# Rework of peer_gates: batched one-hot building, weighting moved to GpSimd, all eight PSUM banks in rotation

A Trainium2 kernel in raw Bass, reviewed for correctness before it was run.

## The reference

~~~python
import math
import jax, jax.numpy as jnp
from jax import lax
import numpy as np
D_MODEL = 1024
BATCH = 1
SEQ = 512
DEPTH = 2
N_A_LAYERS = DEPTH // 2
N_B_LAYERS = DEPTH - N_A_LAYERS
DEEPNORM_ALPHA = (2 * DEPTH) ** 0.25
DEEPNORM_BETA = (8 * DEPTH) ** -0.25
LN_EPS = 1e-5
RMS_EPS = 1e-6
GDN_HEADS = 8
GDN_DK = 128
GDN_DV = 128
GDN_CONV = 4
GDN_CHUNK = 64
GDN_QK = GDN_HEADS * GDN_DK
GDN_V = GDN_HEADS * GDN_DV
GDN_IN = 2 * GDN_QK + 2 * GDN_V + 2 * GDN_HEADS
MLA_HEADS = 16
MLA_NOPE = 64
MLA_ROPE = 32
MLA_V = 64
MLA_KV_RANK = 256
MLA_Q_RANK = 384
MLA_QBLOCK = 128
ROPE_THETA = 10000.0
PEER_HEADS = 8
PEER_NKEYS = 128
PEER_N = PEER_NKEYS * PEER_NKEYS
PEER_DQ = 256
PEER_DHALF = PEER_DQ // 2
PEER_TOPK = 16
PEER_TOKEN_BLOCK = 512
kernel_name = 'yoco_gdn_mla_peer_deepnorm'
def layer_norm(x, g, b):
    xf = x.astype(jnp.float32)
    mu = xf.mean(-1, keepdims=True)
    var = jnp.square(xf - mu).mean(-1, keepdims=True)
    return ((xf - mu) * lax.rsqrt(var + LN_EPS) * g.astype(jnp.float32) + b.astype(jnp.float32)).astype(x.dtype)
def rms_norm(x, g):
    xf = x.astype(jnp.float32)
    return (xf * lax.rsqrt(jnp.mean(xf * xf, -1, keepdims=True) + RMS_EPS) * g.astype(jnp.float32)).astype(x.dtype)
def l2_normalize(x):
    xf = x.astype(jnp.float32)
    return xf * lax.rsqrt(jnp.sum(xf * xf, -1, keepdims=True) + RMS_EPS)
def rope(x, positions):
    half = MLA_ROPE // 2
    inv_freq = ROPE_THETA ** (-jnp.arange(half, dtype=jnp.float32) / half)
    ang = positions.astype(jnp.float32)[..., None] * inv_freq
    ang = ang.reshape(ang.shape[:2] + (1,) * (x.ndim - 3) + (half,))
    cos, sin = jnp.cos(ang), jnp.sin(ang)
    xf = x.astype(jnp.float32)
    x1, x2 = xf[..., :half], xf[..., half:]
    return jnp.concatenate([x1 * cos - x2 * sin, x2 * cos + x1 * sin], -1).astype(x.dtype)
def causal_depthwise_conv(x, w):
    c = x.shape[-1]
    return lax.conv_general_dilated(x, w[:, None, :].astype(x.dtype), window_strides=(1,),
                                    padding=[(GDN_CONV - 1, 0)],
                                    dimension_numbers=('NWC', 'WIO', 'NWC'),
                                    feature_group_count=c)
def chunk_gated_delta_rule(q, k, v, g, beta):
    b, s, h, dk = q.shape
    dv = v.shape[-1]
    c = GDN_CHUNK
    n = s // c
    def to_chunks(t):
        t = t.reshape((b, n, c, h) + t.shape[3:])
        return jnp.moveaxis(t, (1, 3), (0, 2))
    q = to_chunks(q * dk ** -0.5)
    k = to_chunks(k)
    v = to_chunks(v)
    beta = to_chunks(beta)
    g = jnp.cumsum(to_chunks(g), axis=-1)
    tril = jnp.tril(jnp.ones((c, c), bool))
    strict = jnp.tril(jnp.ones((c, c), bool), -1)
    gdiff = jnp.where(tril, g[..., :, None] - g[..., None, :], 0.0)
    decay = jnp.where(tril, jnp.exp(gdiff), 0.0)
    k_beta = k * beta[..., None]
    lower = jnp.where(strict, jnp.einsum('nbhcd,nbhed->nbhce', k_beta, k) * decay, 0.0)
    rhs = jnp.concatenate([v * beta[..., None], k_beta * jnp.exp(g)[..., None]], -1)
    sol = lax.linalg.triangular_solve(lower, rhs, left_side=True, lower=True, unit_diagonal=True)
    u, w = sol[..., :dv], sol[..., dv:]
    def step(state, inp):
        q_i, k_i, u_i, w_i, g_i, decay_i = inp
        v_new = u_i - jnp.einsum('bhcd,bhde->bhce', w_i, state)
        attn = jnp.einsum('bhcd,bhed->bhce', q_i, k_i) * decay_i
        o = (jnp.einsum('bhcd,bhde->bhce', q_i * jnp.exp(g_i)[..., None], state)
             + jnp.einsum('bhce,bhef->bhcf', attn, v_new))
        g_last = g_i[..., -1:]
        state = (state * jnp.exp(g_last)[..., None]
                 + jnp.einsum('bhcd,bhce->bhde', k_i * jnp.exp(g_last - g_i)[..., None], v_new))
        return state, o
    state0 = jnp.zeros((b, h, dk, dv), jnp.float32)
    _, o = lax.scan(step, state0, (q, k, u, w, g, decay))
    return jnp.moveaxis(o, (0, 2), (1, 3)).reshape(b, s, h, dv)
def gated_deltanet(h, w_in, conv_w, a_log, dt_bias, norm_g, w_out):
    b, s, _ = h.shape
    proj = h @ w_in
    qkv, z, b_logit, a_logit = jnp.split(
        proj, [2 * GDN_QK + GDN_V, 2 * GDN_QK + 2 * GDN_V, 2 * GDN_QK + 2 * GDN_V + GDN_HEADS], -1)
    qkv = jax.nn.silu(causal_depthwise_conv(qkv, conv_w))
    q, k, v = jnp.split(qkv, [GDN_QK, 2 * GDN_QK], -1)
    q = l2_normalize(q.reshape(b, s, GDN_HEADS, GDN_DK))
    k = l2_normalize(k.reshape(b, s, GDN_HEADS, GDN_DK))
    v = v.reshape(b, s, GDN_HEADS, GDN_DV).astype(jnp.float32)
    beta = jax.nn.sigmoid(b_logit.astype(jnp.float32))
    g = -jnp.exp(a_log.astype(jnp.float32)) * jax.nn.softplus(a_logit.astype(jnp.float32) + dt_bias.astype(jnp.float32))
    o = chunk_gated_delta_rule(q, k, v, g, beta)
    o = rms_norm(o, norm_g) * jax.nn.silu(z.reshape(b, s, GDN_HEADS, GDN_DV).astype(jnp.float32))
    return o.reshape(b, s, GDN_V).astype(h.dtype) @ w_out
def mla_shared_kv(h, positions, w_kv_a, kv_norm_g, w_uk, w_uv):
    b, s, _ = h.shape
    kv = h @ w_kv_a
    c_kv = rms_norm(kv[..., :MLA_KV_RANK], kv_norm_g)
    k_rope = rope(kv[..., MLA_KV_RANK:], positions)
    k_nope = (c_kv @ w_uk).reshape(b, s, MLA_HEADS, MLA_NOPE)
    v = (c_kv @ w_uv).reshape(b, s, MLA_HEADS, MLA_V)
    return k_nope, k_rope, v
def mla_attention(h, positions, k_nope, k_rope, v, w_qa, q_norm_g, w_qb, w_out):
    b, s, _ = h.shape
    q = (rms_norm(h @ w_qa, q_norm_g) @ w_qb).reshape(b, s, MLA_HEADS, MLA_NOPE + MLA_ROPE)
    q_nope = q[..., :MLA_NOPE]
    q_rope = rope(q[..., MLA_NOPE:], positions)
    nb = s // MLA_QBLOCK
    scale = (MLA_NOPE + MLA_ROPE) ** -0.5
    key_pos = jnp.arange(s)
    def blocks(t):
        return jnp.moveaxis(t.reshape((b, nb, MLA_QBLOCK) + t.shape[2:]), 1, 0)
    def attend(inp):
        qn, qr, blk = inp
        sc = (jnp.einsum('bqhd,bkhd->bhqk', qn, k_nope, preferred_element_type=jnp.float32)
              + jnp.einsum('bqhr,bkr->bhqk', qr, k_rope, preferred_element_type=jnp.float32))
        qpos = blk * MLA_QBLOCK + jnp.arange(MLA_QBLOCK)
        sc = jnp.where(key_pos[None, :] <= qpos[:, None], sc * scale, -jnp.inf)
        p = jax.nn.softmax(sc, -1).astype(v.dtype)
        return jnp.einsum('bhqk,bkhd->bqhd', p, v)
    o = lax.map(attend, (blocks(q_nope), blocks(q_rope), jnp.arange(nb)))
    o = jnp.moveaxis(o, 0, 1).reshape(b, s, MLA_HEADS * MLA_V)
    return o @ w_out
def peer(h, w_q, sub_keys, u_tab, v_tab):
    b, s, d = h.shape
    t = b * s
    tb = math.gcd(t, PEER_TOKEN_BLOCK)
    xs = h.reshape(t // tb, tb, d)
    def block(xb):
        q = (xb @ w_q).reshape(tb, PEER_HEADS, 2, PEER_DHALF)
        sc = jnp.einsum('thpd,hpnd->thpn', q, sub_keys, preferred_element_type=jnp.float32)
        top_s, top_i = lax.top_k(sc, PEER_TOPK)
        cand_s = top_s[:, :, 0, :, None] + top_s[:, :, 1, None, :]
        cand_id = top_i[:, :, 0, :, None] * PEER_NKEYS + top_i[:, :, 1, None, :]
        best_s, best_j = lax.top_k(cand_s.reshape(tb, PEER_HEADS, PEER_TOPK * PEER_TOPK), PEER_TOPK)
        ids = jnp.take_along_axis(cand_id.reshape(tb, PEER_HEADS, PEER_TOPK * PEER_TOPK), best_j, -1)
        gate = jax.nn.softmax(best_s, -1).reshape(tb, PEER_HEADS * PEER_TOPK)
        ids = ids.reshape(tb, PEER_HEADS * PEER_TOPK)
        hid = jnp.einsum('td,ted->te', xb, u_tab[ids], preferred_element_type=jnp.float32)
        act = (gate * jax.nn.gelu(hid, approximate=False)).astype(xb.dtype)
        return jnp.einsum('te,ted->td', act, v_tab[ids])
    return lax.map(block, xs).reshape(b, s, d)
def setup_inputs(seed: int = 0) -> dict:
    key = jax.random.key(seed)
    ks = jax.random.split(key, 32)
    f32 = jnp.float32
    def dense(k, shape, fan_in, scale=1.0):
        return jax.random.normal(k, shape, f32) * (scale * fan_in ** -0.5)
    def gain(k, shape):
        return 1.0 + 0.02 * jax.random.normal(k, shape, f32)
    x = jax.random.normal(ks[0], (BATCH, SEQ, D_MODEL), f32)
    offset = jax.random.randint(ks[1], (BATCH, 1), 0, 4096, dtype=jnp.int32)
    positions = offset + jnp.arange(SEQ, dtype=jnp.int32)[None, :]
    a_w_in = jnp.concatenate([
        dense(ks[2], (N_A_LAYERS, D_MODEL, 2 * GDN_QK), D_MODEL),
        dense(ks[3], (N_A_LAYERS, D_MODEL, GDN_V), D_MODEL, DEEPNORM_BETA),
        dense(ks[4], (N_A_LAYERS, D_MODEL, GDN_V + 2 * GDN_HEADS), D_MODEL),
    ], -1)
    a_conv_w = dense(ks[5], (N_A_LAYERS, GDN_CONV, 2 * GDN_QK + GDN_V), GDN_CONV)
    a_a_log = jnp.log(jax.random.uniform(ks[6], (N_A_LAYERS, GDN_HEADS), f32, 1.0, 16.0))
    dt = jnp.exp(jax.random.uniform(ks[7], (N_A_LAYERS, GDN_HEADS), f32, math.log(1e-3), math.log(1e-1)))
    a_dt_bias = jnp.log(jnp.expm1(dt))
    a_norm_g = gain(ks[8], (N_A_LAYERS, GDN_DV))
    a_w_out = dense(ks[9], (N_A_LAYERS, GDN_V, D_MODEL), GDN_V, DEEPNORM_BETA)
    kv_w_a = dense(ks[10], (D_MODEL, MLA_KV_RANK + MLA_ROPE), D_MODEL)
    kv_norm_g = gain(ks[11], (MLA_KV_RANK,))
    kv_w_uk = dense(ks[12], (MLA_KV_RANK, MLA_HEADS * MLA_NOPE), MLA_KV_RANK)
    kv_w_uv = dense(ks[13], (MLA_KV_RANK, MLA_HEADS * MLA_V), MLA_KV_RANK, DEEPNORM_BETA)
    b_w_qa = dense(ks[14], (N_B_LAYERS, D_MODEL, MLA_Q_RANK), D_MODEL)
    b_q_norm_g = gain(ks[15], (N_B_LAYERS, MLA_Q_RANK))
    b_w_qb = dense(ks[16], (N_B_LAYERS, MLA_Q_RANK, MLA_HEADS * (MLA_NOPE + MLA_ROPE)), MLA_Q_RANK)
    b_w_out = dense(ks[17], (N_B_LAYERS, MLA_HEADS * MLA_V, D_MODEL), MLA_HEADS * MLA_V, DEEPNORM_BETA)
    peer_w_q = dense(ks[18], (DEPTH, D_MODEL, PEER_HEADS * PEER_DQ), D_MODEL)
    peer_sub_keys = dense(ks[19], (DEPTH, PEER_HEADS, 2, PEER_NKEYS, PEER_DHALF), PEER_DHALF)
    peer_u = dense(ks[20], (DEPTH, PEER_N, D_MODEL), D_MODEL)
    peer_v = jax.random.normal(ks[21], (DEPTH, PEER_N, D_MODEL), f32) * DEEPNORM_BETA
    ln_g = gain(ks[22], (DEPTH, 2, D_MODEL))
    ln_b = 0.02 * jax.random.normal(ks[23], (DEPTH, 2, D_MODEL), f32)
    return {'x': x, 'positions': positions,
            'a_w_in': a_w_in, 'a_conv_w': a_conv_w, 'a_a_log': a_a_log, 'a_dt_bias': a_dt_bias,
            'a_norm_g': a_norm_g, 'a_w_out': a_w_out,
            'kv_w_a': kv_w_a, 'kv_norm_g': kv_norm_g, 'kv_w_uk': kv_w_uk, 'kv_w_uv': kv_w_uv,
            'b_w_qa': b_w_qa, 'b_q_norm_g': b_q_norm_g, 'b_w_qb': b_w_qb, 'b_w_out': b_w_out,
            'peer_w_q': peer_w_q, 'peer_sub_keys': peer_sub_keys, 'peer_u': peer_u, 'peer_v': peer_v,
            'ln_g': ln_g, 'ln_b': ln_b}
def reference(x, positions, a_w_in, a_conv_w, a_a_log, a_dt_bias, a_norm_g, a_w_out,
              kv_w_a, kv_norm_g, kv_w_uk, kv_w_uv, b_w_qa, b_q_norm_g, b_w_qb, b_w_out,
              peer_w_q, peer_sub_keys, peer_u, peer_v, ln_g, ln_b):
    h = x
    k_nope = k_rope = v_shared = None
    for layer in range(DEPTH):
        if layer < N_A_LAYERS:
            i = layer
            mix = gated_deltanet(h, a_w_in[i], a_conv_w[i], a_a_log[i], a_dt_bias[i], a_norm_g[i], a_w_out[i])
        else:
            if layer == N_A_LAYERS:
                k_nope, k_rope, v_shared = mla_shared_kv(h, positions, kv_w_a, kv_norm_g, kv_w_uk, kv_w_uv)
            j = layer - N_A_LAYERS
            mix = mla_attention(h, positions, k_nope, k_rope, v_shared, b_w_qa[j], b_q_norm_g[j], b_w_qb[j], b_w_out[j])
        h = layer_norm(DEEPNORM_ALPHA * h + mix, ln_g[layer, 0], ln_b[layer, 0])
        h = layer_norm(DEEPNORM_ALPHA * h + peer(h, peer_w_q[layer], peer_sub_keys[layer], peer_u[layer], peer_v[layer]),
                       ln_g[layer, 1], ln_b[layer, 1])
    return h
_drawn_inputs = setup_inputs
def setup_inputs(seed=0):
    import zlib
    import numpy as np
    out = dict(_drawn_inputs(seed))
    spreads = {}
    factors = {'kv_norm_g': 8.0, 'b_q_norm_g': 8.0}
    for name, (base, spread) in spreads.items():
        noise = np.random.default_rng([zlib.crc32(name.encode()), seed]).standard_normal(out[name].shape)
        drawn = base * np.exp(spread * noise) if base else spread * noise
        out[name] = __import__('jax').numpy.asarray(drawn.astype(out[name].dtype))
    for name, factor in factors.items():
        out[name] = (out[name] * factor).astype(out[name].dtype)
    return out
~~~

## The kernel before

This version passed the check below.

Parts that the change does not touch are left out, as marked.

~~~python
import math
from contextlib import ExitStack
import concourse.bass as bass
import concourse.mybir as mybir
F32 = mybir.dt.float32
F32R = mybir.dt.float32r
U32 = mybir.dt.uint32
I32 = mybir.dt.int32
ALU = mybir.AluOpType
ACT = mybir.ActivationFunctionType
AX = mybir.AxisListType
P = 128
SEQ = 512
TT = SEQ // P
D = 1024
KC = D // P
BANK = 512
HALVES = D // BANK
DEPTH = 2
ALPHA = (2 * DEPTH) ** 0.25
LN_EPS = 1e-5
RMS_EPS = 1e-6
HEADS = 8
NKEYS = 128
TOPK = 16
SETS = 2 * HEADS
NEG = -3.0e38
class Chain:
    def __init__(self, eng, sem, before=0, alone=None):
        self.eng, self.sem, self.before, self.count, self.alone = eng, sem, before, 0, alone
    def link(self, ins):
# ... lines 32 to 41 left out
class Stage:
# ... lines 43 to 52 left out
    def sb(self, name, shape, dt=F32):
        return self.ctx.enter_context(self.nc.sbuf_tensor(f"{self.name}_{name}", shape, dt))
    def ps(self, name, shape, dt=F32):
        return self.ctx.enter_context(self.nc.psum_tensor(f"{self.name}_{name}", shape, dt))
    def sem(self, name):
        self.sems.append(self.nc.alloc_semaphore(name=f"{self.name}_{name}"))
# ... lines 59 to 61 left out
def make_constants(nc, c):
    with Stage(nc, "const") as s:
        zeroed, made, itoa, copied = s.sem("zeroed"), s.sem("made"), s.sem("iota"), s.sem("copied")
        iota_i = s.sb("iota_i", [P, P], I32)
        with s.block() as block:
            @block.gpsimd
            def _(pool):
                nc.gpsimd.memset(c["ident"][:], 0.0).then_inc(zeroed, 1)
                nc.gpsimd.memset(c["ones"][:], 1.0).then_inc(zeroed, 1)
                nc.gpsimd.iota(iota_i[:], pattern=[[1, P]], base=0, channel_multiplier=0).then_inc(itoa, 1)
                pool.wait_ge(zeroed, 2)
                nc.gpsimd.affine_select(out=c["ident"][:], in_=c["ident"][:], compare_op=ALU.not_equal, fill=1.0,
                                        base=0, pattern=[[-1, P]], channel_multiplier=1).then_inc(made, 1)
# ... lines 75 to 80 left out
                nc.gpsimd.affine_select(out=c["block16"][:].rearrange("p (b j) -> p b j", j=16),
                                        in_=c["ones"][:].rearrange("p (b j) -> p b j", j=16),
                                        compare_op=ALU.is_ge, fill=0.0,
                                        base=0, pattern=[[-16, P // 16], [0, 16]], channel_multiplier=1).then_inc(made, 1)
                pool.wait_ge(made, 5)
                nc.gpsimd.affine_select(out=c["block16"][:].rearrange("p (b j) -> p b j", j=16),
                                        in_=c["block16"][:].rearrange("p (b j) -> p b j", j=16),
# ... lines 88 to 90 left out
            def _(dve):
                dve.wait_ge(itoa, 1)
                nc.vector.tensor_copy(c["iota"][:], iota_i[:]).then_inc(copied, 1)
                dve.wait_ge(made, 6)
                dve.wait_ge(copied, 1)
def transpose_tokens(nc, c, h, hT):
    with Stage(nc, f"t{nc.next_id()}") as s:
        flipped, taken = s.sem("flipped"), s.sem("taken")
        bank = [s.ps(f"bank{i}", [P, BANK]) for i in range(2)]
        with s.block() as block:
            @block.tensor
            def _(pe):
                for k in range(KC):
                    if k >= 2:
                        pe.wait_ge(taken, k - 1)
                    for t in range(TT):
                        last = nc.tensor.transpose(bank[k % 2][:, t * P:(t + 1) * P], h[:, t, k * P:(k + 1) * P],
                                                   c["ident"][:])
                    last.then_inc(flipped, 1)
            @block.vector
            def _(dve):
                for k in range(KC):
                    dve.wait_ge(flipped, k + 1)
                    nc.vector.tensor_copy(hT[:, k, :], bank[k % 2][:]).then_inc(taken, 1)
                dve.wait_ge(taken, KC)
def peer_select(nc, c, name, hT, w_q, sub_keys, giT):
    SLABS = SETS * P // BANK
    PER = BANK // P
    with Stage(nc, name) as s:
# ... lines 120 to 122 left out
        qT = [s.sb(f"qT{i}", [P, SEQ]) for i in range(2)]
        masked = s.sb("masked", [P, TT, NKEYS])
        best = s.sb("best", [P, TT, TOPK])
        besti = s.sb("besti", [P, TT, TOPK], U32)
# ... lines 127 to 135 left out
        numt = s.sb("numt", [P, SETS, TOPK])
        hot = s.sb("hot", [P, HEADS, TOPK * TOPK])
        mass = s.sb("mass", [P, HEADS])
        picks = s.sb("picks", [P, 3, HEADS * TOPK])
# ... lines 140 to 142 left out
        chain, passed = s.sem("chain"), s.sem("passed")
        logits, expd, picked, turned, done = s.sem("logits"), s.sem("expd"), s.sem("picked"), s.sem("turned"), s.sem("done")
        qps = [s.ps(f"qps{i}", [P, SEQ]) for i in range(2)]
        sps = [s.ps(f"sps{i}", [P, TT, NKEYS]) for i in range(2)]
        tps = s.ps("tps", [P, 4, P])
        gps = s.ps("gps", [P, 3, P])
        wq_v = w_q.rearrange("(k p) (s n) -> s p k n", p=P, n=BANK)
        ROUND1 = 2 * PER
        with s.block() as block:
            @block.sync
            def _(sp):
                sp.dma_start(keys[:], sub_keys.rearrange("h p n d -> n (h p) d")).then_inc(load_k, 16)
                with sp.Fori(0, SLABS // 2) as i:
                    for b in range(2):
                        sp.wait_ge(projected, i * ROUND1 + 1)
                        sp.dma_start(wslab[b][:], wq_v[bass.ds(2 * i + b, 1)]).then_inc(load_w[b], 16)
            @block.tensor
            def _(pe):
# ... lines 161 to 168 left out
                pe.wait_ge(ktaken, SETS // 4)
                with pe.Fori(0, SLABS // 2) as i:
                    def score(n):
                        pe.wait_ge(qready, i * ROUND1 + n + 1)
                        pe.wait_ge(ranked, i * ROUND1 + n + 1)
                        for t in range(TT):
                            last = nc.tensor.matmul(sps[n % 2][:, t, :], qT[n % 2][:, t * P:(t + 1) * P],
                                                    keysT[:, bass.ds(i * ROUND1 + n, 1), :], start=True, stop=True)
                        last.then_inc(scored, 1)
                    for b in range(2):
# ... lines 179 to 187 left out
                    score(ROUND1 - 1)
                with pe.Fori(0, TT) as i:
                    pe.wait_ge(picked, i + 1)
                    for j in range(3):
# ... lines 192 to 194 left out
            def _(act):
                for q in range(SETS // 4):
                    act.wait_ge(kflip, q + 1)
                    nc.scalar.copy(keysT[:, 4 * q:4 * q + 4, :], tps[:]).then_inc(ktaken, 1)
                with act.Fori(0, SLABS // 2) as i:
                    for n in range(ROUND1):
                        act.wait_ge(projected, i * ROUND1 + n + 2)
                        if n >= 2:
                            act.wait_ge(scored, i * ROUND1 + n - 1)
                        nc.scalar.copy(qT[n % 2][:], qps[n % 2][:]).then_inc(qready, 1)
                with act.Fori(0, TT) as i:
                    act.wait_ge(logits, i + 1)
                    nc.scalar.activation(picks[:, 0, :], picks[:, 0, :], ACT.Exp).then_inc(expd, 1)
            @block.vector
            def _(dve):
                nc.vector.memset(mass[:], 0.0).then_inc(ranked, 2)
                PER_SET = 5
                with dve.Fori(0, SLABS // 2) as i:
                    ch = Chain(dve, chain, i * (ROUND1 * PER_SET), passed)
                    for n in range(ROUND1):
                        sc, e = sps[n % 2], i * ROUND1 + n
                        dve.wait_ge(scored, e + 1)
                        dve.sem_inc(passed, 1)
                        for t in range(TT):
                            last = nc.vector.max(best[:, t, 0:8], sc[:, t, :])
# ... lines 220 to 234 left out
                PER_TILE = 18
                with dve.Fori(0, TT) as i:
                    ch = Chain(dve, chain, SETS * PER_SET + i * PER_TILE, passed)
                    nc.vector.tensor_copy(valt[:].unsqueeze(2), val[:, :, bass.ds(i, 1), :])
# ... lines 239 to 241 left out
                    cand4 = cand[:].rearrange("p h (a b) -> p h a b", a=TOPK)
                    hot4 = hot[:].rearrange("p h (a b) -> p h a b", a=TOPK)
                    for hh in range(HEADS):
                        last = nc.vector.tensor_tensor(cand4[:, hh],
                                                       v4[:, hh, 0].unsqueeze(2).broadcast_to([P, TOPK, TOPK]),
                                                       v4[:, hh, 1].unsqueeze(1).broadcast_to([P, TOPK, TOPK]), ALU.add)
                    ch.link(last)
                    for hh in range(HEADS):
                        last = nc.vector.max(top[:, hh, 0:8], cand[:, hh, :])
                    ch.link(last)
                    for hh in range(HEADS):
                        nc.vector.max_index(topi[:, hh, 0:8], top[:, hh, 0:8], cand[:, hh, :])
                        last = nc.vector.match_replace(candm[:, hh, :], top[:, hh, 0:8], cand[:, hh, :], NEG)
                    ch.link(last)
                    for hh in range(HEADS):
                        last = nc.vector.max(top[:, hh, 8:16], candm[:, hh, :])
                    ch.link(last)
                    for hh in range(HEADS):
                        last = nc.vector.max_index(topi[:, hh, 8:16], top[:, hh, 8:16], candm[:, hh, :])
                    ch.link(last)
                    g3 = picks[:, 0, :].rearrange("p (h k) -> p h k", k=TOPK)
                    last = nc.vector.tensor_tensor(g3, top[:], top[:, :, 0:1].broadcast_to([P, HEADS, TOPK]), ALU.subtract)
                    last.then_inc(logits, 1)
                    for side, (op, k) in enumerate(((ALU.logical_shift_right, 4), (ALU.bitwise_and, 15))):
                        ch.link(nc.vector.tensor_scalar(digit[:], topi[:].rearrange("p h k -> p (h k)"), k, None, op))
                        ch.link(nc.vector.tensor_copy(digitf[:], digit[:]))
                        ch.link(nc.vector.tensor_tensor(hot[:].rearrange("p h (k a) -> p (h k) a", a=TOPK),
                                                        digitf[:].unsqueeze(2).broadcast_to([P, HEADS * TOPK, TOPK]),
                                                        c["iota"][:, 0:TOPK].unsqueeze(1).broadcast_to([P, HEADS * TOPK, TOPK]),
                                                        ALU.is_equal))
                        for hh in range(HEADS):
                            last = nc.vector.tensor_tensor(hot4[:, hh], hot4[:, hh],
                                                           n4[:, hh, side].unsqueeze(1).broadcast_to([P, TOPK, TOPK]), ALU.mult)
                        ch.link(last)
                        ch.link(nc.vector.tensor_reduce(picks[:, 1 + side, :], hot[:].rearrange("p h (k a) -> p (h k) a", a=TOPK),
                                                        axis=AX.X, op=ALU.add))
                    dve.wait_ge(expd, i + 1)
                    ch.link(nc.vector.tensor_reduce(mass[:], g3, axis=AX.X, op=ALU.add))
                    ch.link(nc.vector.reciprocal(mass[:], mass[:]))
                    last = nc.vector.tensor_tensor(g3, g3, mass[:].unsqueeze(2).broadcast_to([P, HEADS, TOPK]), ALU.mult)
                    last.then_inc(picked, 1)
                    dve.wait_ge(turned, i + 1)
                    nc.vector.tensor_copy(giT[:, :, bass.ds(i * P, P)], gps[:]).then_inc(done, 1)
                    dve.wait_ge(done, i + 1)
                    ch.end(PER_TILE)
def peer_gates(nc, c, name, giT, gates):
    RING = 8
    ROUNDS = P // RING
    with Stage(nc, name) as s:
        first = [s.sb(f"first{i}", [P, NKEYS]) for i in range(RING)]
        second = [s.sb(f"second{i}", [P, NKEYS]) for i in range(RING)]
        grid = [s.sb(f"grid{i}", [P, NKEYS, P]) for i in range(2)]
        raised = s.sb("raised", [P, 1])
        bank = [s.ps(f"bank{i}", [P, 4, P]) for i in range(4)]
        zero, zeroed = s.sb("zero", [P, 1]), s.sem("zeroed")
        hot, spread, filled, stored = s.sem("hot"), s.sem("spread"), s.sem("filled"), s.sem("stored")
        with s.block() as block:
            @block.vector
            def _(dve):
                with dve.Fori(0, TT * ROUNDS) as i:
                    for r in range(RING):
                        if r % 4 == 0:
                            dve.wait_ge(spread, 2 * i + 1)
                        at = i * RING + r
                        nc.vector.tensor_scalar(first[r][:], c["iota"][:], giT[:, 1, bass.ds(at, 1)],
                                                giT[:, 0, bass.ds(at, 1)], ALU.is_equal, ALU.mult)
                        last = nc.vector.tensor_scalar(second[r][:], c["iota"][:], giT[:, 2, bass.ds(at, 1)],
                                                       None, ALU.is_equal)
                        if r % 4 == 3:
                            last.then_inc(hot, 1)
            @block.tensor
            def _(pe):
                starts_at_one(pe, spread)
                with pe.Fori(0, TT * ROUNDS // 2) as i:
                    for q in range(4):
                        pe.wait_ge(hot, 4 * i + q + 1)
                        pe.wait_ge(filled, 4 * i + q + 1)
                        for j in range(4):
                            r = (4 * q + j) % RING
                            last = nc.tensor.matmul(bank[q][:, j, :], second[r][:], first[r][:], start=True, stop=True)
                        last.then_inc(spread, 1)
            @block.scalar
            def _(act):
                act.wait_ge(zeroed, 1)
                nc.scalar.copy(raised[:, 0:1], zero[:, 0:1]).then_inc(filled, 4)
                with act.Fori(0, TT // 2) as pair:
                    for half in range(2):
                        act.wait_ge(stored, 32 * pair + 16)
                        with act.Fori(0, ROUNDS // 2) as i:
                            for q in range(4):
                                act.wait_ge(spread, (2 * pair + half) * (2 * ROUNDS) + 4 * i + q + 2)
                                nc.scalar.copy(grid[half][:, :, bass.ds(16 * i + 4 * q, 4)],
                                               bank[q][:].rearrange("p t n -> p n t")).then_inc(filled, 1)
            @block.gpsimd
            def _(pool):
                nc.gpsimd.memset(zero[:], 0.0).then_inc(zeroed, 1)
            @block.sync
            def _(sp):
                sp.sem_inc(stored, 16)
                for t in range(TT):
                    sp.wait_ge(filled, 4 + (t + 1) * P // 4)
                    sp.dma_start(gates[:, :, t * P:(t + 1) * P], grid[t % 2][:]).then_inc(stored, 16)
                sp.wait_ge(stored, 16 * (TT + 1))
def peer_experts(nc, c, name, hT, acc, u_tab, v_tab, gates):
    BLOCKS = NKEYS
    GROUP = 4
    OUTS = TT * HALVES
    with Stage(nc, name) as s:
        hTh, hTl = s.sb("hTh", [P, KC, SEQ], F32R), s.sb("hTl", [P, KC, SEQ], F32R)
        u = [s.sb(f"u{i}", [P, D]) for i in range(GROUP)]
        v = [s.sb(f"v{i}", [P, D]) for i in range(GROUP)]
        vh = [s.sb(f"vh{i}", [P, D], F32R) for i in range(GROUP)]
        vl = [s.sb(f"vl{i}", [P, D], F32R) for i in range(GROUP)]
        g = [s.sb(f"g{i}", [P, SEQ]) for i in range(GROUP)]
        uTh = [s.sb(f"uTh{i}", [P, KC, P], F32R) for i in range(2)]
        uTl = [s.sb(f"uTl{i}", [P, KC, P], F32R) for i in range(2)]
        act_h = [s.sb(f"acth{i}", [P, SEQ], F32R) for i in range(GROUP)]
        act_l = [s.sb(f"actl{i}", [P, SEQ], F32R) for i in range(GROUP)]
        gel = [s.sb(f"gel{i}", [P, SEQ]) for i in range(2)]
        eased = s.sb("eased", [P, 1])
        tps = [s.ps(f"tps{i}", [P, BANK]) for i in range(2)]
        hps = [s.ps(f"hps{i}", [P, SEQ]) for i in range(2)]
        ops = [s.ps(f"ops{i}", [P, BANK]) for i in range(4)]
        load_u = [s.sem(f"load_u{i}") for i in range(GROUP)]
        load_v = [s.sem(f"load_v{i}") for i in range(GROUP)]
        load_g = [s.sem(f"load_g{i}") for i in range(GROUP)]
        flip, u_high, u_low = s.sem("flip"), s.sem("u_high"), s.sem("u_low")
        v_high, v_low = s.sem("v_high"), s.sem("v_low")
        hid, gelued, gated, gated_high, gated_low = (s.sem(n) for n in ("hid", "gelued", "gated", "gated_high", "gated_low"))
        summed, added = s.sem("summed"), s.sem("added")
        h_high, h_low = s.sem("h_high"), s.sem("h_low")
        u_v = u_tab.rearrange("(b p) d -> b p d", p=P)
        v_v = v_tab.rearrange("(b p) d -> b p d", p=P)
        ROUND = 2 * GROUP
        f32 = lambda ap: ap.bitcast(F32)
        rows = lambda ap: ap.rearrange("p k n -> p (k n)")
        with s.block() as block:
            @block.sync
            def _(sp):
                with sp.Fori(0, BLOCKS // ROUND) as i:
                    for b in range(ROUND):
                        at = i * ROUND + b
                        sp.wait_ge(gated, i * ROUND + b - GROUP + 2 if b >= GROUP else i * ROUND + 1)
                        sp.dma_start(u[b % GROUP][:], u_v[bass.ds(at, 1)]).then_inc(load_u[b % GROUP], 16)
                        sp.dma_start(g[b % GROUP][:], gates[:, bass.ds(at, 1), :]).then_inc(load_g[b % GROUP], 16)
                        sp.wait_ge(v_low, i * ROUND + b - GROUP + 2 if b >= GROUP else i * ROUND + 1)
                        sp.dma_start(v[b % GROUP][:], v_v[bass.ds(at, 1)]).then_inc(load_v[b % GROUP], 16)
            @block.tensor
            def _(pe):
                starts_at_one(pe, flip, summed)
                pe.wait_ge(h_low, 1)
                with pe.Fori(0, BLOCKS // ROUND) as i:
                    def flip_block(b):
                        pe.wait_ge(load_u[b % GROUP], 16 * (2 * i + b // GROUP + 1))
                        pe.wait_ge(u_low, 2 * (i * ROUND + b) + 1)
                        for half in range(2):
                            for j in range(4):
                                k = 4 * half + j
                                last = nc.tensor.transpose(tps[half][:, j * P:(j + 1) * P], u[b % GROUP][:, k * P:(k + 1) * P],
                                                           c["ident"][:])
                            last.then_inc(flip, 1)
                    for grp in range(2):
# ... lines 404 to 417 left out
                        for part in range(OUTS // 4):
                            for x in range(GROUP):
# ... lines 420 to 423 left out
                                for o in range(4):
                                    t, half = (4 * part + o) // HALVES, (4 * part + o) % HALVES
                                    if x == 0:
                                        pe.wait_ge(added, i * 2 * OUTS + grp * OUTS + 4 * part + o + OUTS - 3)
                                    for n, (lhsT, rhs) in enumerate(((act_h, vh), (act_h, vl), (act_l, vh))):
                                        last = nc.tensor.matmul(ops[o][:], lhsT[x][:, t * P:(t + 1) * P],
                                                                rhs[x][:, half * BANK:(half + 1) * BANK],
                                                                start=(x == 0 and n == 0), stop=(x == GROUP - 1 and n == 2))
                                    if x == GROUP - 1:
                                        last.then_inc(summed, 1)
            @block.scalar
            def _(act):
                nc.scalar.copy(rows(hTh[:]), rows(hT[:])).then_inc(h_high, 1)
                with act.Fori(0, BLOCKS // ROUND) as i:
                    def split_u(b):
                        for half in range(2):
                            act.wait_ge(flip, 2 * (i * ROUND + b) + half + 2)
                            if b >= 2 and half == 0:
                                act.wait_ge(hid, i * ROUND + b - 1)
                            nc.scalar.copy(rows(uTh[b % 2][:, 4 * half:4 * half + 4, :]), tps[half][:]).then_inc(u_high, 1)
                    def gated_part(b):
                        act.wait_ge(gated, i * ROUND + b + 2)
                        nc.scalar.copy(act_h[b % GROUP][:], gel[b % 2][:]).then_inc(gated_high, 1)
                    for grp in range(2):
# ... lines 448 to 462 left out
                        gated_part(GROUP * grp + GROUP - 1)
            @block.gpsimd
            def _(pool):
                starts_at_one(pool, v_low)
                with pool.Fori(0, BLOCKS // ROUND) as i:
                    for b in range(ROUND):
                        pool.wait_ge(v_high, i * ROUND + b + 1)
                        x = b % GROUP
                        nc.gpsimd.tensor_tensor(vl[x][:], v[x][:], f32(vh[x][:]), ALU.subtract).then_inc(v_low, 1)
            @block.vector
            def _(dve):
# ... lines 474 to 476 left out
                nc.vector.tensor_tensor(rows(hTl[:]), rows(hT[:]), f32(rows(hTh[:])), ALU.subtract).then_inc(h_low, 1)
                with dve.Fori(0, BLOCKS // ROUND) as i:
                    def split_u(b):
                        for half in range(2):
                            dve.wait_ge(u_high, 2 * (i * ROUND + b) + half + 1)
                            if b >= 2 and half == 0:
                                dve.wait_ge(hid, i * ROUND + b - 1)
                            nc.vector.tensor_tensor(rows(uTl[b % 2][:, 4 * half:4 * half + 4, :]), tps[half][:],
                                                    f32(rows(uTh[b % 2][:, 4 * half:4 * half + 4, :])),
                                                    ALU.subtract).then_inc(u_low, 1)
                    for grp in range(2):
# ... lines 488 to 499 left out
                        for o in range(OUTS):
                            dve.wait_ge(summed, (2 * i + grp) * OUTS + o + 2)
                            dve.wait_ge(added, (2 * i + grp) * OUTS + o + 1)
                            t, half = o // HALVES, o % HALVES
                            nc.vector.tensor_tensor(acc[:, t, half * BANK:(half + 1) * BANK],
                                                    acc[:, t, half * BANK:(half + 1) * BANK], ops[o % 4][:],
                                                    ALU.add).then_inc(added, 1)
GDN_HEADS = 8
GDN_QKV = 3 * GDN_HEADS
CONV = 4
def gdn_project(nc, c, name, xT, w_in, conv_w, qkvT, z, logits):
    SLABS = GDN_QKV * P // BANK
    PER = BANK // P
    ROUND = 2 * PER
    with Stage(nc, name) as s:
# ... lines 515 to 526 left out
        with s.block() as block:
            @block.sync
            def _(sp):
                sp.dma_start(taps[0:CONV * GDN_QKV, :], conv_w.rearrange("j (t c) -> (j t) c", c=P)).then_inc(load_taps, 16)
                with nc.allow_non_contiguous_dma(reason="sixteen columns"):
                    sp.dma_start(wtail[:], w_in[:, (SLABS + 2) * BANK:].rearrange("(k p) n -> p k n", p=P)).then_inc(load_taps, 16)
                with sp.Fori(0, SLABS // 2) as i:
                    for b in range(2):
                        sp.wait_ge(projected, i * ROUND + 1)
# ... lines 536 to 573 left out
            def _(dve):
# ... lines 575 to 578 left out
                with dve.Fori(0, SLABS // 2) as i:
                    ch = Chain(dve, mixed, i * (ROUND * (CONV - 1)))
                    for n in range(ROUND):
                        at = i * ROUND + n
                        src, dst = pp[n % 4], conv[n % 2]
                        dve.wait_ge(projected, at + 2)
                        dve.wait_ge(silued, at + 1)
                        def tap(j):
                            return tapsT[:, bass.ds(at + j * GDN_QKV, 1)]
# ... lines 588 to 596 left out
            def _(act):
                act.wait_ge(taps_ready, 1)
                nc.scalar.copy(conv[1][:, 0:1], tapsT[:, 0:1]).then_inc(silued, 2)
                with act.Fori(0, SLABS // 2) as i:
                    for n in range(ROUND):
                        at = i * ROUND + n
                        act.wait_ge(convolved, at + 5)
                        nc.scalar.activation(qkvT[:, bass.ds(at, 1), :], conv[n % 2][:].unsqueeze(1), ACT.Silu).then_inc(silued, 1)
                for n in range(2 * TT):
                    act.wait_ge(zmade, n + 1)
# ... lines 607 to 611 left out
def gdn_normalize(nc, c, name, qkvT):
    GROUP = 4
    with Stage(nc, name) as s:
# ... lines 615 to 621 left out
        with s.block() as block:
# ... lines 623 to 637 left out
            def _(pe):
                starts_at_one(pe, summed)
                with pe.Fori(0, rounds) as i:
                    for n in range(GROUP):
                        pe.wait_ge(squared, i * GROUP + n + 1)
                        pe.wait_ge(rooted, i * GROUP + 1)
                        nc.tensor.matmul(total[n][:], c["ones"][:], sq[n][:], start=True, stop=True).then_inc(summed, 1)
            @block.vector
            def _(dve):
# ... lines 647 to 649 left out
                with dve.Fori(0, rounds) as i:
# ... lines 651 to 653 left out
                    for n in range(GROUP):
                        dve.wait_ge(halved, i * GROUP + n + 1)
                        at = qkvT[:, bass.ds(i * GROUP + n, 1), :]
                        nc.vector.tensor_tensor(at, at, rt[n][:].unsqueeze(1), ALU.mult).then_inc(scaled, 1)
                dve.wait_ge(scaled, rounds * GROUP + 1)
def gdn_gates(nc, c, name, logits, a_log, dt_bias, gate):
    H = GDN_HEADS
    with Stage(nc, name) as s:
# ... lines 662 to 667 left out
        with s.block() as block:
# ... lines 669 to 706 left out
            def _(pe):
                pe.wait_ge(chain, 9)
                nc.tensor.matmul(sums[:, 0, :], c["upper"][:], flat(gate["g"][:]), start=True, stop=True)
                nc.tensor.matmul(sums[:, 1, :], c["ones"][:], flat(gate["g"][:]), start=True, stop=True).then_inc(summed, 1)
class Steps:
    def __init__(self, names, heads):
# ... lines 713 to 718 left out
def gdn_recur(nc, c, name, qkvT, gate, o):
    G = 2
    H, C = GDN_HEADS, TT
    PE_STEPS = Steps("row kk knat vnat qk decT LT L2 U2 Y1 L4 U4 Y2 L8 Y3 YT N NT W0 N2 N2T W1 N4T W2 wT "
                     + " ".join(f"v{n} s{n} o{n}" for n in range(C)), G)
    ACT_STEPS = Steps("gB kS vS dec expRow decMT U L2 L4 L8 YT N N2 N4T wT " + " ".join(f"v{n} o{n}" for n in range(C)), G)
    DVE_STEPS = Steps("gap decM qg kbg kdec vb L0 L attnT LD UD UO Y0 U2 Y1 U4 Y2 Y3 NT W0 N2T W1 W2 "
                      + " ".join(f"s{n}" for n in range(C)), G)
    with Stage(nc, name) as s:
# ... lines 728 to 732 left out
        UD = [s.sb(f"UD{j}", [P, C, P]) for j in range(G)]
# ... lines 734 to 743 left out
        with s.block() as block:
            @block.tensor
            def _(pe):
                starts_at_one(pe, pe_done)
                with pe.Fori(0, H // G) as i:
# ... lines 749 to 798 left out
                    for n in range(C):
# ... lines 800 to 807 left out
                        for j in range(G):
                            from_act(f"v{n}", j)
                            nc.tensor.matmul(ps(f"s{n}", j)[:, 0, :], b["kdec"][j][:, n, :], b["vnew"][j][:, n, :],
                                             start=True, stop=True).then_inc(pe_done, 1)
                        for j in range(G):
                            if n:
                                nc.tensor.matmul(ps(f"o{n}", j)[:, 0, :], b["qg"][j][:, n, :], state[j][:],
                                                 start=True, stop=False)
                            nc.tensor.matmul(ps(f"o{n}", j)[:, 0, :], b["attnT"][j][:, n, :], b["vnew"][j][:, n, :],
                                             start=(n == 0), stop=True).then_inc(pe_done, 1)
            @block.scalar
            def _(act):
# ... lines 820 to 912 left out
def gdn_gate_out(nc, c, name, o, z, norm_g):
    H, L = GDN_HEADS, TT * GDN_HEADS
# ... lines 915 to 942 left out
def project_out(nc, c, name, oT, w_out, h):
    with Stage(nc, name) as s:
# ... lines 945 to 947 left out
        with s.block() as block:
# ... lines 949 to 963 left out
            def _(dve):
                for n in range(TT * HALVES):
                    t, half = n // HALVES, n % HALVES
                    dve.wait_ge(made, n + 1)
                    piece = h[:, t, half * BANK:(half + 1) * BANK]
                    nc.vector.scalar_tensor_tensor(piece, piece, ALPHA, bank[n % 4][:], ALU.mult, ALU.add).then_inc(added, 1)
                dve.wait_ge(added, TT * HALVES)
def normalize(nc, c, name, h, ln_g, ln_b):
    with Stage(nc, name) as s:
# ... lines 973 to 977 left out
        with s.block() as block:
# ... lines 979 to 1003 left out
            def _(act):
                act.wait_ge(chain, 2)
                nc.scalar.activation(std[:], mv[:, :, 1], ACT.Sqrt, bias=eps[:]).then_inc(rooted, 1)
def gdn_layer(nc, c, h, w_in, conv_w, a_log, dt_bias, norm_g, w_out, debug=None):
    with Stage(nc, "gdn") as s:
        o, z = s.sb("o", [P, TT, D]), s.sb("z", [P, TT, D])
# ... lines 1010 to 1032 left out
MLA_HEADS, NOPE, ROPE, VDIM = 16, 64, 32, 64
QK = NOPE + ROPE
HALF = ROPE // 2
KV_RANK, Q_RANK = 256, 384
THETA = 10000.0
TWO_PI = 2.0 * math.pi
# ... lines 1039 to 1045 left out
def rope_tables(nc, c, name, positions, cos, sin):
    MAGIC = 1.5 * 2.0 ** 23
    EDGE = 3.1415925
# ... lines 1049 to 1084 left out
def mla_project(nc, c, name, hT, w_kv_a, kv_norm_g, w_uk, w_uv, w_qa, q_norm_g, w_qb, cos, sin, q, k, v):
    KV = KV_RANK + ROPE
    with Stage(nc, name) as s:
# ... lines 1088 to 1102 left out
        with s.block() as block:
# ... lines 1104 to 1112 left out
            NT = (KV_RANK + Q_RANK) // P
# ... lines 1114 to 1151 left out
            def _(act):
                n = 0
                for dst, width in ((kv, KV), (qa, Q_RANK)):
                    for t in range(TT):
                        act.wait_ge(made, n + 1)
                        nc.scalar.copy(dst[:, t, :], bank[n % 4][:, 0:width]).then_inc(taken, 1)
                        n += 1
                for done in (3, 8):
                    act.wait_ge(chain, done)
                    width = KV_RANK if done == 3 else Q_RANK
                    nc.scalar.activation(sr[:], ss[:], ACT.Sqrt, bias=eps[:], scale=1.0 / width).then_inc(rooted, 1)
                for dstT in (kvT, qaT):
                    for kc in range(dstT.shape[1]):
                        act.wait_ge(made, n + 1)
                        nc.scalar.copy(dstT[:, kc, :], bank[n % 4][:]).then_inc(taken, 1)
                        n += 1
                for t in range(TT):
# ... lines 1169 to 1179 left out
            def _(dve):
# ... lines 1181 to 1183 left out
                for at, (m, width, g, ready) in enumerate(((kv, KV_RANK, gkv, kvready), (qa, Q_RANK, gq, qaready))):
                    x = m[:, :, 0:width]
                    dve.wait_ge(taken, TT * (at + 1))
                    ch.link(nc.vector.tensor_tensor(sq[:, :, 0:width], x, x, ALU.mult))
                    ch.link(nc.vector.tensor_reduce(ss[:], sq[:, :, 0:width], axis=AX.X, op=ALU.add))
                    dve.wait_ge(rooted, at + 1)
                    ch.link(nc.vector.reciprocal(sr[:], sr[:]))
                    ch.link(nc.vector.tensor_tensor(x, x, sr[:].unsqueeze(2).broadcast_to([P, TT, width]), ALU.mult))
# ... lines 1192 to 1211 left out
def mla_attend(nc, c, name, q, k, v, o):
    G = 2
    SCALE = QK ** -0.5
    PE_STEPS = Steps("qT kT s3 s0 s2 s1 p3 p02 p1 o", G)
    ACT_STEPS = Steps("qs ks qT e3 e0 e2 e1 p3", G)
    DVE_STEPS = Steps("kT x3 x0 x2 x1 nb p02 p1 rr o", G)
    with Stage(nc, name) as s:
# ... lines 1219 to 1230 left out
        with s.block() as block:
            @block.tensor
            def _(pe):
                pe.wait_ge(masked, 1)
                starts_at_one(pe, pe_done)
                with pe.Fori(0, MLA_HEADS // G) as r:
# ... lines 1237 to 1246 left out
                    for i in (3, 0, 2, 1):
                        for j in range(G):
# ... lines 1249 to 1252 left out
                            nc.tensor.matmul(sc, qT[j][0:QK, i * P:(i + 1) * P], kT[j][0:QK, 0:(i + 1) * P], start=True, stop=False)
                            nc.tensor.matmul(sc[:, i * P:], c["ident"][:], far[:], start=False, stop=True).then_inc(pe_done, 1)
                    for step, dst, tiles, ready in (("p3", A, (3,), "e3"), ("p02", B, (0, 2), "e2"), ("p1", E, (1,), "e1")):
                        for j in range(G):
# ... lines 1257 to 1294 left out
            def _(dve):
                nc.vector.tensor_scalar(far[:], c["lower"][:], -1.0, 1.0e30, ALU.add, ALU.mult).then_inc(masked, 1)
                starts_at_one(dve, dve_done)
                with dve.Fori(0, MLA_HEADS // G) as r:
# ... lines 1299 to 1307 left out
                    for j in range(G):
                        dve.wait_ge(dve_done, DVE_STEPS.after(r, "x1", j))
                        nc.vector.tensor_scalar(nb[j][:], mx[j][:], -SCALE, None, ALU.mult).then_inc(dve_done, 1)
                    for j in range(G):
                        pe_at("p02", j)
# ... lines 1313 to 1341 left out
def peer_layer(nc, c, name, h, hT, w_q, sub_keys, u_tab, v_tab, gates):
# ... lines 1343 to 1346 left out
    with Stage(nc, f"{name}a") as s:
        scaled = s.sem("scaled")
        with s.block() as block:
            @block.vector
            def _(dve):
                nc.vector.tensor_scalar(h[:], h[:], ALPHA, None, ALU.mult).then_inc(scaled, 1)
                dve.wait_ge(scaled, 1)
    peer_experts(nc, c, f"{name}e", hT, h, u_tab, v_tab, gates)
def yoco_trunk(nc, x, positions, a_w_in, a_conv_w, a_a_log, a_dt_bias, a_norm_g, a_w_out, kv_w_a, kv_norm_g, kv_w_uk,
               kv_w_uv, b_w_qa, b_q_norm_g, b_w_qb, b_w_out, peer_w_q, peer_sub_keys, peer_u, peer_v, ln_g, ln_b, out):
    gates = nc.dram_tensor("gates", [P, NKEYS, SEQ], F32).ap()
    tokens = lambda ap: ap.rearrange("a (t p) d -> p (a t) d", p=P)
    with Stage(nc, "trunk") as s:
# ... lines 1360 to 1383 left out
        with s.block() as block:
            @block.sync
            def _(sp):
                sp.dma_start(tokens(out), h[:]).then_inc(stored, 16)
                sp.wait_ge(stored, 16)
_INS = ["x", "positions", "a_w_in", "a_conv_w", "a_a_log", "a_dt_bias", "a_norm_g", "a_w_out", "kv_w_a", "kv_norm_g",
        "kv_w_uk", "kv_w_uv", "b_w_qa", "b_q_norm_g", "b_w_qb", "b_w_out", "peer_w_q", "peer_sub_keys", "peer_u",
        "peer_v", "ln_g", "ln_b"]
def kernel(**inputs):
# ... lines 1393 to 1398 left out
    for name in _INS:
        a = _np.ascontiguousarray(inputs[name])
        arrays[f"in_{name}_dram"] = a
        args.append(nc.dram_tensor(f"in_{name}_dram", a.shape, _mybir.dt.from_np(a.dtype), kind="ExternalInput").ap())
    args.append(nc.dram_tensor("out_dram", (1, SEQ, D), _mybir.dt.float32, kind="ExternalOutput").ap())
# ... lines 1404 to 1407 left out
~~~

## The change

The stage builds the one-hot matrices for eight tokens per VectorE instruction instead of two small instructions per token. The multiplication by the gate moves to GpSimd. Four SBUF slots of eight tokens and eight PSUM banks of four tokens let VectorE, GpSimd, TensorE and ScalarE each run ahead of the next. `spread` and `filled` start at `QUADS`, so the first pass over the slots and banks needs no special case.

~~~diff
--- before.py
+++ after.py
@@ -284,63 +284,74 @@
                     nc.vector.tensor_copy(giT[:, :, bass.ds(i * P, P)], gps[:]).then_inc(done, 1)
                     dve.wait_ge(done, i + 1)
                     ch.end(PER_TILE)
 def peer_gates(nc, c, name, giT, gates):
-    RING = 8
-    ROUNDS = P // RING
+    BATCH = 8
+    QUAD = 4
+    BATCHES = P // BATCH
+    SLOTS = 4
     with Stage(nc, name) as s:
-        first = [s.sb(f"first{i}", [P, NKEYS]) for i in range(RING)]
-        second = [s.sb(f"second{i}", [P, NKEYS]) for i in range(RING)]
+        first = [s.sb(f"first{i}", [P, BATCH, NKEYS]) for i in range(SLOTS)]
+        second = [s.sb(f"second{i}", [P, BATCH, NKEYS]) for i in range(SLOTS)]
         grid = [s.sb(f"grid{i}", [P, NKEYS, P]) for i in range(2)]
-        raised = s.sb("raised", [P, 1])
-        bank = [s.ps(f"bank{i}", [P, 4, P]) for i in range(4)]
-        zero, zeroed = s.sb("zero", [P, 1]), s.sem("zeroed")
-        hot, spread, filled, stored = s.sem("hot"), s.sem("spread"), s.sem("filled"), s.sem("stored")
-        with s.block() as block:
-            @block.vector
-            def _(dve):
-                with dve.Fori(0, TT * ROUNDS) as i:
-                    for r in range(RING):
-                        if r % 4 == 0:
-                            dve.wait_ge(spread, 2 * i + 1)
-                        at = i * RING + r
-                        nc.vector.tensor_scalar(first[r][:], c["iota"][:], giT[:, 1, bass.ds(at, 1)],
-                                                giT[:, 0, bass.ds(at, 1)], ALU.is_equal, ALU.mult)
-                        last = nc.vector.tensor_scalar(second[r][:], c["iota"][:], giT[:, 2, bass.ds(at, 1)],
-                                                       None, ALU.is_equal)
-                        if r % 4 == 3:
-                            last.then_inc(hot, 1)
+        raised, zero = s.sb("raised", [P, 1]), s.sb("zero", [P, 1])
+        bank = [s.ps(f"bank{i}", [P, QUAD, P]) for i in range(2 * SLOTS)]
+        first_hot, second_hot, spread, filled, stored = (s.sem(n) for n in ("first_hot", "second_hot", "spread", "filled", "stored"))
+        zeroed, weighted = s.sem("zeroed"), s.sem("weighted")
+        ROUNDS = TT * BATCHES // SLOTS
+        QUADS = 2 * SLOTS
+        with s.block() as block:
+            @block.vector
+            def _(dve):
+                with dve.Fori(0, ROUNDS) as i:
+                    for r in range(SLOTS):
+                        dve.wait_ge(spread, i * QUADS + 2 * r + 1)
+                        at = (i * SLOTS + r) * BATCH
+                        for side, hot, done in ((1, first, first_hot), (2, second, second_hot)):
+                            nc.vector.tensor_tensor(hot[r][:], c["iota"][:].unsqueeze(1).broadcast_to([P, BATCH, NKEYS]),
+                                                    giT[:, side, bass.ds(at, BATCH)].unsqueeze(2).broadcast_to([P, BATCH, NKEYS]),
+                                                    ALU.is_equal).then_inc(done, 1)
+            @block.gpsimd
+            def _(pool):
+                nc.gpsimd.memset(zero[:], 0.0).then_inc(zeroed, 1)
+                with pool.Fori(0, ROUNDS) as i:
+                    for r in range(SLOTS):
+                        at = (i * SLOTS + r) * BATCH
+                        pool.wait_ge(first_hot, i * SLOTS + r + 1)
+                        nc.gpsimd.tensor_tensor(first[r][:], first[r][:],
+                                                giT[:, 0, bass.ds(at, BATCH)].unsqueeze(2).broadcast_to([P, BATCH, NKEYS]),
+                                                ALU.mult).then_inc(weighted, 1)
             @block.tensor
             def _(pe):
-                starts_at_one(pe, spread)
-                with pe.Fori(0, TT * ROUNDS // 2) as i:
-                    for q in range(4):
-                        pe.wait_ge(hot, 4 * i + q + 1)
-                        pe.wait_ge(filled, 4 * i + q + 1)
-                        for j in range(4):
-                            r = (4 * q + j) % RING
-                            last = nc.tensor.matmul(bank[q][:, j, :], second[r][:], first[r][:], start=True, stop=True)
-                        last.then_inc(spread, 1)
+                pe.sem_inc(spread, QUADS)
+                with pe.Fori(0, ROUNDS) as i:
+                    for r in range(SLOTS):
+                        pe.wait_ge(weighted, i * SLOTS + r + 1)
+                        pe.wait_ge(second_hot, i * SLOTS + r + 1)
+                        for half in range(2):
+                            pe.wait_ge(filled, i * QUADS + 2 * r + half + 1)
+                            for m in range(QUAD):
+                                tok = half * QUAD + m
+                                last = nc.tensor.matmul(bank[2 * r + half][:, m, :], second[r][:, tok, :], first[r][:, tok, :],
+                                                        start=True, stop=True)
+                            last.then_inc(spread, 1)
             @block.scalar
             def _(act):
                 act.wait_ge(zeroed, 1)
-                nc.scalar.copy(raised[:, 0:1], zero[:, 0:1]).then_inc(filled, 4)
+                nc.scalar.copy(raised[:], zero[:]).then_inc(filled, QUADS)
                 with act.Fori(0, TT // 2) as pair:
                     for half in range(2):
                         act.wait_ge(stored, 32 * pair + 16)
-                        with act.Fori(0, ROUNDS // 2) as i:
-                            for q in range(4):
-                                act.wait_ge(spread, (2 * pair + half) * (2 * ROUNDS) + 4 * i + q + 2)
-                                nc.scalar.copy(grid[half][:, :, bass.ds(16 * i + 4 * q, 4)],
+                        with act.Fori(0, BATCHES // SLOTS) as i:
+                            for q in range(QUADS):
+                                act.wait_ge(spread, (2 * pair + half) * (2 * BATCHES) + i * QUADS + q + QUADS + 1)
+                                nc.scalar.copy(grid[half][:, :, bass.ds(QUAD * (i * QUADS + q), QUAD)],
                                                bank[q][:].rearrange("p t n -> p n t")).then_inc(filled, 1)
-            @block.gpsimd
-            def _(pool):
-                nc.gpsimd.memset(zero[:], 0.0).then_inc(zeroed, 1)
             @block.sync
             def _(sp):
                 sp.sem_inc(stored, 16)
                 for t in range(TT):
-                    sp.wait_ge(filled, 4 + (t + 1) * P // 4)
+                    sp.wait_ge(filled, QUADS + (t + 1) * 2 * BATCHES)
                     sp.dma_start(gates[:, :, t * P:(t + 1) * P], grid[t % 2][:]).then_inc(stored, 16)
                 sp.wait_ge(stored, 16 * (TT + 1))
 def peer_experts(nc, c, name, hT, acc, u_tab, v_tab, gates):
     BLOCKS = NKEYS
~~~

## The check

The check is the build for the chip, then a run in the instruction-level simulator with its race detector on. The run must end, and the outputs must be finite and agree with the reference within bounds. The ways it can end:

A. it passes
B. a data race: two accesses to the same memory (SBUF, PSUM or DRAM) that nothing orders, a PSUM bank conflict among them
C. a semaphore race: a wait that different increments can meet, or an increment or clear that is not ordered with a wait and can change what the wait sees
D. deadlock or hang: instructions wait on each other for ever, whether the build finds the cycle, the simulator stops, or the run times out
E. NaN or inf turns up in an output or on the way
F. wrong values: finite, but they differ from the reference by more than the check allows
G. a read of memory that was never written or still holds another tile's data, or an access out of bounds
H. the build refuses the kernel: no space, an operand or instruction that the hardware rules do not allow, or a check of the builder such as low-precision accumulation
I. the chip stops the program with an error

## The review, before the run

The constants are BATCHES = 16, SLOTS = 4, ROUNDS = 16 and QUADS = 8. Write s = 4i + r for the slot use (0..63) and n = 8i + 2r + half for the quad (0..127).

**`first`/`second` reuse, VectorE against TensorE (least trusted).** VectorE overwrites all eight tokens of `first[r]` and `second[r]` after `dve.wait_ge(spread, i * QUADS + 2 * r + 1)`, which is spread >= 2s + 1. `spread` starts at 8 through `pe.sem_inc(spread, QUADS)`. Each quad then adds one, so quad n leaves it at n + 9.

The previous use of the slot is s - 4, with quads 2s - 8 and 2s - 7. They leave the semaphore at 2s + 1 and 2s + 2. The wait therefore covers only the first half of the batch.

At i = 1, r = 0 the wait is for 9, which quad 0 alone satisfies. Quad 1 still has to read `second[0][:, 4:8, :]` and `first[0][:, 4:8, :]`. VectorE may already be rewriting both.

No other line closes the gap:
- VectorE has no other wait in the loop.
- GpSimd's wait on `first_hot` comes after the overwrite.
- TensorE's waits on `weighted` and `second_hot` order quad 1 after the old write, not before the new one.

The old code waited for `2 * i + 1` from a start of 1. That value was reached only after both groups of the previous round. Here the matching threshold is 2r + 2, which is still at most 8 on the first trip and would cost nothing.

Timing often hides the gap, because VectorE is probably the slowest stage. It does not hide it when ScalarE stalls on `stored` before quad 64:
- TensorE fills eight banks and stops before quad 72, with `spread` at 80.
- VectorE, at s = 40, waits for 81.
- Quad 72 wakes VectorE while quad 73 still waits for `filled`, so live tokens can be overwritten.

A happens-before race detector should report it at the second trip in any case.

**PSUM banks.** TensorE waits for filled >= n + 1. With a start of 8, that means the copy of quad n - 8 is done, so the bank is free. ScalarE waits for spread >= n + 9, which is exactly quad n done. `bank[q]` and `bank[2 * r + half]` are the same bank. Each matmul is closed with `start=True, stop=True` on its own columns, so nothing accumulates across matmuls. Safe.

**`first` between VectorE, GpSimd and TensorE.** GpSimd waits for first_hot >= s + 1 and increments `weighted`. TensorE waits for weighted >= s + 1 and second_hot >= s + 1. Each of these semaphores has one incrementing engine. Safe on the way in.

**`grid` and the store.** Each t gives 4 × 8 = 32 increments of `filled`, and SP waits for 8 + 32(t + 1). ScalarE returns to a grid buffer at stored >= 48, after both earlier stores. Token columns 4(8i + q) cover 0..127. Safe, and no wait cycle appears.

**Start values.** `zero` is set by GpSimd, waited on through `zeroed`, and then copied with an increment of 8. No read precedes a write.

**Space.** Eight 2 KiB banks fill PSUM exactly, assuming no PSUM tensor is held by an outer stage. SBUF here is 16 + 16 + 128 = 160 KiB. With `h`, `hT`, `giT` and the constants it comes to about 202 KiB, against roughly 208 KiB usable by the Trainium skill's SBUF page. It is tight but should fit, though the trunk's allocations are partly hidden.

**Operands and numerics.** GpSimd touches SBUF only. The broadcasts are [P, 8, 128] on both sides. `is_equal` followed by `mult` gives the same product as the fused form. The row and column roles of `second` and `first` are unchanged.

Chances: A 5%, B 84%, C 2%, D 1%, E 0.5%, F 2%, G 0.5%, H 4.5%, I 0.5%.

Forecast: B

## The result

The version failed with a data race.

~~~text
RaceCondition: Single-core race (core 0)
WRITE(p0g_first0) without proper synchronization with prior op READ(p0g_first0) which is PE instruction #1636, but this WRITE is only synchronized with PE instructions through #1635.
Prior Instruction I-4104 :  PE Matmult wait:S[p0g_filled]>=R[PE_tmp_4101] out=[dt.float32@p0g_bank1_set:[[512, 128], [1, 128]]] in=[dt.float32@p0g_first0_set+512:[[1024, 128], [1, 128]], dt.float32@p0g_second0_set+512:[[1024, 128], [1, 128]]] start_tensor_calc=True stop_tensor_calc=True tile_size=(128, 128) tile_position=(0, 0) 
Current Instruction I-3943 : DVE TensorTensor out=[dt.float32@p0g_first0_set:[[1024, 128], [1, 1024]]] in=[dt.float32@trunk_iota_set:[[128, 128], [0, 8], [1, 128]], dt.float32@p0k_giT_set:R[DVE_tmp_3952][[1536, 128], [1, 8], [0, 128]]] op=AluOpType.is_equal  update:S[p0g_first_hot]++1
~~~

## The repair

A later version passed the same check. Against the failing version:

~~~diff
--- before.py
+++ after.py
@@ -298,19 +298,19 @@
         first_hot, second_hot, spread, filled, stored = (s.sem(n) for n in ("first_hot", "second_hot", "spread", "filled", "stored"))
         zeroed, weighted = s.sem("zeroed"), s.sem("weighted")
         ROUNDS = TT * BATCHES // SLOTS
         QUADS = 2 * SLOTS
         with s.block() as block:
             @block.vector
             def _(dve):
                 with dve.Fori(0, ROUNDS) as i:
                     for r in range(SLOTS):
-                        dve.wait_ge(spread, i * QUADS + 2 * r + 1)
+                        dve.wait_ge(spread, i * QUADS + 2 * r + 2)
                         at = (i * SLOTS + r) * BATCH
                         for side, hot, done in ((1, first, first_hot), (2, second, second_hot)):
                             nc.vector.tensor_tensor(hot[r][:], c["iota"][:].unsqueeze(1).broadcast_to([P, BATCH, NKEYS]),
                                                     giT[:, side, bass.ds(at, BATCH)].unsqueeze(2).broadcast_to([P, BATCH, NKEYS]),
                                                     ALU.is_equal).then_inc(done, 1)
             @block.gpsimd
             def _(pool):
                 nc.gpsimd.memset(zero[:], 0.0).then_inc(zeroed, 1)
                 with pool.Fori(0, ROUNDS) as i:
~~~

## Why

The fault is one threshold in VectorE's loop: `dve.wait_ge(spread, i * QUADS + 2 * r + 1)`. That wait guards the overwrite of `first[r][:]` and `second[r][:]`, which hold eight tokens each. TensorE reads those eight tokens in two quads of four and increments `spread` once per quad.

Let s = 4i + r be the slot use. `pe.sem_inc(spread, QUADS)` starts the semaphore at 8, so quad n leaves it at n + 9. The previous use of the same slot is s - 4, read by quads 2s - 8 and 2s - 7. They leave `spread` at 2s + 1 and 2s + 2.

The wait asks for 8i + 2r + 1 = 2s + 1. It is met when the first half has been read, while the second half may still be unread. On the first trip the largest threshold is 7, below the start of 8, so nothing is checked there. The defect begins at i = 1.

No other wait helps. VectorE has none in the loop. TensorE's waits on `weighted` and `second_hot` order its reads after the old write, not before the new one. GpSimd's wait on `first_hot` is met only after the overwrite.

The tool's message has this shape. The current instruction is VectorE's `is_equal` into `p0g_first0`, so r = 0. The prior instruction is a matmul into the start of `p0g_bank1`, reading `p0g_first0_set+512` and `p0g_second0_set+512`. An offset of 512 elements is four tokens of 128, so this is half = 1, m = 0, and it carries the wait on `p0g_filled`.

The tool says the write is synchronized with PE instructions "only" through #1635, and the read is #1636. That fits #1635 being the last matmul of half 0, whose increment satisfied the wait, with half 1 starting one instruction later.

The repair changes that one line to `i * QUADS + 2 * r + 2`, which is 2s + 2: the value after the second quad of the previous use. Matmuls finish in program order, so both halves have then been read. GpSimd's in-place access is covered too, because those matmuls waited for `weighted`.

On the first trip the threshold is at most 8, already met by the start value, so no stall or cycle is added there. This is a true ordering, not a silenced check, and the version with only this line changed passed.

The bank rotation, the `filled` and `stored` thresholds, the broadcasts, the in-place multiply on GpSimd and the start value of 8 needed no change; all stand as they were in the passing version.

The message prints no trip number. Nor does it show whether any value would have come out wrong. The same wait guards `second` and the other three slots, but the race reported is on `first0`.

## On a chip

The fault could do harm on a chip: VectorE could replace tokens 4 to 7 of a slot before TensorE reads them, giving wrong gates. This rests on the code and on the Trainium skill's architecture overview, which calls unsynchronized concurrent access to the same memory by independent engines a real hazard. Whether real timing would open the window is not run.

## The review in hindsight

The review was right in cause and letter. The deciding step was counting `spread` per quad and comparing it with what one slot holds: "They leave the semaphore at 2s + 1 and 2s + 2. The wait therefore covers only the first half of the batch." It also named the threshold that the repair uses, "2r + 2", and noted that it costs nothing on the first trip.

Checking the old loop strengthened the case. There `2 * i + 1` from a start of 1 meant that both groups of the previous round were done, so the ending `+ 1` had been correct before the start value and the grouping changed.

One statement goes a little past the evidence. "VectorE is probably the slowest stage" has no measurement behind it. It does not affect the conclusion.

## What to carry to other kernels

When a change makes one buffer serve several increments of its consumer, recount the wait that frees the buffer: it must reach the value left by the last read of the whole buffer, not the first. Write down the start value, the increments per use, and the value after the final reader, then compare that number with the threshold. A first trip that passes on the start value proves nothing about the reuse, so work out the second trip as well.
